# A change to a kernel

A Trainium2 kernel in Tile for eight cores. Each change is traced through the code before it is run; then its result is given, and at the end why.

## The inputs

From the reference program:

~~~python
D_MODEL = 1024
BATCH = 1
SEQ = 512
DEPTH = 2
PLE_DIM = 256
GRID_W = 64
EPS = 1e-6
ROPE_THETA = 10000.0
HA = 4
DH_A = 64
DV_A = 2 * DH_A
WIDTH_A = HA * DV_A
QBLK = 128
CB = 512
CONV_W = 31
HC = 8
DC = 64
WIDTH_C = HC * DC
NA_KR = 8
NA_KC = 16
D_FF = int(math.ceil(8 * D_MODEL / 3 / 256) * 256)
COLS = [
    HA * 2 * DH_A,
    HA * 2 * DH_A,
    WIDTH_A,
    2 * CB,
    WIDTH_C,
    WIDTH_C,
    WIDTH_C,
    3 * D_MODEL,
]
SPLITS = list(np.cumsum(COLS)[:-1].tolist())
D_IN = int(sum(COLS))
kernel_name = "hybrid_diffattn_conformer_natten_block"
_drawn_inputs = setup_float32
def setup_float32(seed: int = 0) -> dict:
    key = jax.random.key(0)
    ks = iter(jax.random.split(key, 32))
    L, D = DEPTH, D_MODEL
    def nrm(shape, scale):
        return jax.random.normal(next(ks), shape, jnp.float32) * scale
    def gain(shape):
        return 1.0 + nrm(shape, 0.02)
    return {
        "x": nrm((BATCH, SEQ, D), 1.0),
        "p": nrm((DEPTH, BATCH, SEQ, PLE_DIM), 1.0),
        "norm_mix": gain((L, D)),
        "w_in": nrm((L, D, D_IN), D ** -0.5),
        "lam_q1": nrm((L, DH_A), 0.1),
        "lam_k1": nrm((L, DH_A), 0.1),
        "lam_q2": nrm((L, DH_A), 0.1),
        "lam_k2": nrm((L, DH_A), 0.1),
        "subln_g": gain((L, DV_A)),
        "conv_w": nrm((L, CONV_W, 1, CB), CONV_W ** -0.5),
        "conv_b": nrm((L, CB), 0.02),
        "cln_g": gain((L, CB)),
        "cln_b": nrm((L, CB), 0.02),
        "rpb": nrm((L, HC, 2 * NA_KR - 1, 2 * NA_KC - 1), 0.02),
        "w_br_a": nrm((L, WIDTH_A, D), WIDTH_A ** -0.5),
        "w_br_b": nrm((L, CB, D), CB ** -0.5),
        "w_br_c": nrm((L, WIDTH_C, D), WIDTH_C ** -0.5),
        "w_o": nrm((L, D, D), D ** -0.5),
        "norm_ffn": gain((L, D)),
        "w_ffn_gate": nrm((L, D, D_FF), D ** -0.5),
        "w_ffn_up": nrm((L, D, D_FF), D ** -0.5),
        "w_ffn_down": nrm((L, D_FF, D), D_FF ** -0.5),
        "norm_ple": gain((L, D)),
        "w_ple_in": nrm((L, PLE_DIM, D), PLE_DIM ** -0.5),
        "w_ple_gate": nrm((L, D, D), D ** -0.5),
        "norm_final": gain((D,)),
    }
def setup_float32(seed=0):
    import zlib
    import numpy as np
    out = dict(_drawn_inputs(seed))
    spreads = {}
    factors = {'norm_mix': 2.743,
     'subln_g': 5.781,
     'conv_b': 3.297,
     'cln_g': 5.805,
     'cln_b': 6.187,
     'rpb': 8.0,
     'norm_ffn': 3.454,
     'norm_ple': 8.0,
     'norm_final': 2.804}
    for name, (base, spread) in spreads.items():
        noise = np.random.default_rng([zlib.crc32(name.encode()), seed]).standard_normal(out[name].shape)
        drawn = base * np.exp(spread * noise) if base else spread * noise
        out[name] = __import__('jax').numpy.asarray(drawn.astype(out[name].dtype))
    for name, factor in factors.items():
        out[name] = (out[name] * factor).astype(out[name].dtype)
    return out
def setup_inputs():
    return {k: jnp.asarray(v).astype(jnp.bfloat16) for k, v in setup_float32(0).items()}
~~~

## The kernel

This version passes the check below. Parts that the changes do not touch are left out, as marked.

~~~python
import math
import numpy as np
import ml_dtypes
import concourse.bass as bass
from concourse import mybir
L, S, D, FF = 2, 512, 1024, 2816
F = 352
EPS = 1e-6
CORES = ("core_a", "core_b", "hbm")
# ... lines 10 to 15 stand in the diff
GROUP = [list(range(8))]
HALF = 256
def input_shard_spec():
    return {
# ... lines 20 to 38 left out
C2 = 0.37524426
def _constants():
    bf = ml_dtypes.bfloat16
    tok = np.arange(S)
# ... lines 43 to 46 left out
    ident = np.eye(128)
    rot = np.zeros((128, 128))
    for m in range(128):
        if m % 64 < 32:
            rot[m + 32, m] = -1.0
# ... lines 52 to 57 left out
    i2 = np.concatenate([np.eye(64), np.eye(64)], 0)
    mask = np.zeros((128, 3, 8, 32))
    for kind, (j, c0) in enumerate(((0, 0), (1, 8), (3, 32))):
        for wi in range(16):
            w = 16 * j + wi
            cs = min(max(w - 8, 0), 48)
# ... lines 64 to 66 left out
    cb = np.concatenate([ident, rot, col, i2, mask.reshape(128, 768)], 1).astype(bf)
# ... lines 68 to 71 left out
    cf = np.concatenate([ident * C2, rot, np.ones((128, 128))], 1).astype(np.float32)
    return cb, hot.astype(bf).reshape(16, 1024), tab, cf
def kernel(tc, ins, outs):
    nc = tc.nc
    cb_np, hot_np, tab_np, cf_np = _constants()
    cb_d = nc.inline_tensor(cb_np, name="cb")
    hot_d = nc.inline_tensor(hot_np, name="hot")
    tab_d = nc.inline_tensor(tab_np, name="tab")
    cf_d = nc.inline_tensor(cf_np, name="cf")
# ... lines 81 to 83 left out
    par = pid % 2
    pools = []
    def pool(name, bufs, space=None):
        cm = tc.sbuf_pool(name=name, bufs=bufs) if space is None else (
            tc.psum_pool(name=name, bufs=bufs) if space == "psum" else
            tc.tile_pool(name=name, bufs=bufs, space=bass.MemoryType.DRAM))
        pools.append(cm)
        return cm.__enter__()
    cst = pool("cst", 1)
    wts = pool("wts", 1)
    rcv = pool("rcv", 1)
    wk = pool("wk", 2)
    ps = pool("ps", 1, "psum")
    dr = pool("dr", 1, "dram")
    def mm(name, shape=None, dt=F32):
        return ps.tile(shape or [128, 512], dt, name=name, tag="mm", bufs=5)
    def tpt(name, shape, dt=BF):
        return ps.tile(shape, dt, name=name, tag="tp", bufs=2)
    def stt(name, shape):
        return ps.tile(shape, F32, name=name, tag="st", bufs=1)
    nc.scalar.preload_act_table_set("exp_and_others")
    xg_ = ins["x"][0].rearrange("(r w) d -> w r d", w=64)
# ... lines 106 to 121 stand in the diff
    loads = []
    NFREE = 27
    def load(out, in_):
        d = nc.sync.dma_start(out=out, in_=in_)
        loads.append(d)
        if len(loads) > NFREE:
            tc.add_manual_dep(d.ins, loads[-3].ins.name, mybir.DependencyInfo(
                mybir.DependencyClass.Sync, mybir.DependencyReason.DATA), reason="loads in flight")
    win, wbra, wbc, wo, wg, wu, wd, wpi, wpg = ([None] * L for _ in range(9))
# ... lines 131 to 133 left out
    PACK = {"a": ("ag", 0), "g": ("ag", 64), "qc": ("qkc", 0), "kc": ("qkc", 64), "vc": ("vv", 0), "v": ("vv", 64)}
    def load_win(l, names):
        w = ins["w_in"][l]
        win[l] = win[l] or {}
        for nm, c0, off, n in SEGS:
            if nm not in names:
                continue
            pk, o = PACK.get(nm, (nm, 0))
            if pk not in win[l]:
                win[l][pk] = wts.tile([128, 8, 192 if pk == "vv" else 128], BF, name=f"w_{pk}{l}", tag=f"w_{pk}")
            t = win[l][pk]
            width = 512 if c0 < 4096 else 1024
            wv = w[:, c0:c0 + width].rearrange("(k p) c -> p k c", p=128)
            for a in range(n // 64):
                b = 8 // (n // 64)
                load(out=t[:, a * b:(a + 1) * b, o:o + n], in_=wv[:, a * b:(a + 1) * b, bass.ds(off, n)])
    MIXSEGS = ("k", "q", "a", "g", "qc", "kc", "vc", "v")
    GATESEGS = ("g0", "g1", "g2")
# ... lines 152 to 161 stand in the diff
        wgu = wts.tile([128, 2, 8, F], BF, name=f"wgu{l}", tag="wgu")
        wg[l] = wgu[:, 0]
        wu[l] = wgu[:, 1]
        for a in range(4):
            for b, nm in enumerate(("w_ffn_gate", "w_ffn_up")):
                load(out=wgu[:, b, 2 * a:2 * a + 2], in_=ins[nm][l].rearrange("(k p) c -> p k c", p=128)[:, 2 * a:2 * a + 2])
        wd[l] = wts.tile([128, 3, D], BF, name=f"wd{l}", tag="wd")
# ... lines 169 to 175 stand in the diff
    def load_p(l):
        t = cst.tile([128, 4, 256], BF, name=f"prow{l}", tag="prow")
        pv = ins["p"][l, 0].rearrange("(r w) d -> w r d", w=64)
        for i in range(4):
            load(out=t[:, i, :], in_=pv[16 * i:16 * i + 16])
# ... lines 181 to 192 stand in the diff
        nc.sync.dma_start(out=tab[:, a], in_=tab_d[:, a, :])
    load_win(0, ("qc", "kc", "vc", "v"))
    cwr = cst.tile([16, L, 128], BF, name="cwr")
    nc.vector.memset(cwr[:], 0.0)
    for l in range(L):
        w = ins["conv_w"][l].rearrange("t a c -> (t a c)")
# ... lines 199 to 202 left out
    g.dma_start(out=pad[:, 16:16 + 465], in_=ins["rpb"][:, 0].rearrange("l a b -> l (a b)"))
    shf = cst.tile([16, L, 15, 48], BF, name="shf")
    for l in range(L):
        pbase = pad[l, :]
        g.dma_start(out=shf[:, l], in_=bass.AP(pbase.tensor, pbase.offset, [[1, 16], [31, 15], [1, 48]]))
    hot = cst.tile([16, 8, 128], BF, name="hot")
    g.dma_start(out=hot[:].rearrange("p a b -> p (a b)"), in_=hot_d[:, :])
    g.dma_start(out=rows[8:9, :], in_=ins["norm_mix"][1:2, bass.ds(pid * 128, 128)])
    g.dma_start(out=rows[9:11, :], in_=ins["norm_ffn"][:, :])
    g.dma_start(out=rows[11:13, :], in_=ins["norm_ple"][:, :])
    g.dma_start(out=rows[13:14, :], in_=ins["norm_final"][:].rearrange("(a b) -> a b", a=1))
    g.dma_start(out=rows[14:16, :], in_=ins["subln_g"][:, :])
    g.dma_start(out=rows[16:18, 0:64], in_=ins["conv_b"][:, :])
    g.dma_start(out=rows[18:20, 0:64], in_=ins["cln_g"][:, :])
    g.dma_start(out=rows[20:22, 0:64], in_=ins["cln_b"][:, :])
    for i, nm in enumerate(("lam_q1", "lam_k1", "lam_q2", "lam_k2")):
        g.dma_start(out=rows[22 + 2 * i:24 + 2 * i, 0:64], in_=ins[nm][:, :])
# ... lines 220 to 226 stand in the diff
        nc.vector.tensor_scalar(out=y[:].bitcast(I32), in0=v.bitcast(I32), scalar1=-0.5, scalar2=1597463007.0,
                                op0=ALU.mult, op1=ALU.add)
        if n == 1:
            nc.vector.scalar_tensor_tensor(out=t[:], in0=y[:], scalar=v, in1=y[:], op0=ALU.mult, op1=ALU.mult)
        else:
# ... lines 232 to 241 stand in the diff
    nc.vector.tensor_copy(vec0[:], vp[:])
    ssl = cst.tile([128, 4], F32, name="ssl")
    def row_square(i):
        jk = wk.tile([128, D], BF, name="jk", tag="dee")
        nc.scalar.activation(jk[:], xrow[:, i, :], ACTF.Square, accum_out=ssl[:, i:i + 1])
# ... lines 247 to 260 stand in the diff
    rs0 = rsqrt_s(ssl[:], 4, "x0")
    def bcast(rs, i0, nm):
        bp = stt("bp", [128, HALF])
        for i in range(2):
            nc.tensor.matmul(bp[:, 128 * i:128 * i + 128], lhsT=rs[:, i0 + i:i0 + i + 1].to_broadcast([128, 128]),
                             rhs=identf, start=True, stop=True)
        rb = wk.tile([128, HALF], F32, name="rb_" + nm, tag="rb", bufs=5)
        nc.scalar.copy(rb[:], bp[:])
        return rb
    xres = cst.tile([128, S], F32, name="xres")
    def setup_res():
        xp = tpt("xp", [128, S])
        for i in range(4):
            nc.tensor.transpose(xp[:, 128 * i:128 * i + 128], xrow[:, i, bass.ds(pid * 128, 128)], ident)
        nc.scalar.copy(xres[:], xp[:])
    zp = cst.tile([128, 544], BF, name="zp")
    nc.vector.memset(zp[:], 0.0)
    an = []
    for j in range(4):
        wdt = 256 if j in (0, 3) else 384
        t = cst.tile([128, wdt], BF, name=f"an{j}")
        if wdt == 384:
            nc.gpsimd.memset(t[:], 0.0)
        an.append(t)
    vec = cst.tile([128, 32], F32, name="vec")
    nlam = cst.tile([128, 2], F32, name="nlam")
    subg = cst.tile([128, 2], F32, name="subg")
    gfin = cst.tile([128, 1], F32, name="gfin")
    hgb = cst.tile([64, 4], F32, name="hgb")
    def setup_small():
# ... lines 291 to 297 stand in the diff
        nc.tensor.matmul(lp[:], lhsT=onesf[0:64, :], rhs=prod[:], start=True, stop=True)
        le = cst.tile([128, 4], F32, name="le")
        nc.scalar.activation(le[:], lp[:], ACTF.Exp)
        nc.vector.tensor_tensor(out=nlam[:], in0=le[:, 2:4], in1=le[:, 0:2], op=ALU.subtract)
        nc.vector.tensor_scalar(out=gfin[:], in0=vec[:, 13:14], scalar1=C2, scalar2=None, op0=ALU.mult)
        nc.vector.tensor_scalar(out=hgb[:], in0=vec[0:64, 18:22], scalar1=0.5, scalar2=None, op0=ALU.mult)
        for l in range(L):
            li = 0.8 - 0.6 * math.exp(-0.3 * l)
            nc.vector.tensor_scalar(out=nlam[:, l:l + 1], in0=nlam[:, l:l + 1], scalar1=-li, scalar2=None, op0=ALU.add)
            nc.vector.tensor_scalar(out=subg[:, l:l + 1], in0=vec[:, 14 + l:15 + l], scalar1=(1.0 - li) * C2, scalar2=None, op0=ALU.mult)
    cdiag, bm = [None] * L, [None] * L
    def setup_mixers(l):
        cp = tpt("cp", [128, 16])
        nc.tensor.transpose(cp[:], cwr[:, l, :], ident[0:16, 0:16])
        cw = cst.tile([128, 16], BF, name=f"cw{l}")
        nc.vector.tensor_copy(cw[:], cp[:])
        dg = cst.tile([128, 16, 64], BF, name=f"dg{l}")
        nc.gpsimd.tensor_tensor(out=dg[:], in0=i2.unsqueeze(1).to_broadcast([128, 16, 64]),
                                in1=cw[:].unsqueeze(2).to_broadcast([128, 16, 64]), op=ALU.mult)
        cdiag[l] = dg
        bp = mm("bt", [128, 8, 48])
        for r in range(8):
            nc.tensor.matmul(bp[:], lhsT=hot[:, r, :], rhs=shf[:, l, r:r + 8, :], start=(r == 0), stop=(r == 7))
        t = cst.tile([128, 3, 8, 32], BF, name=f"bm{l}")
        for kind, o in enumerate((16, 8, 0)):
            nc.vector.tensor_tensor(out=t[:, kind], in0=bp[:, :, o:o + 32], in1=mask[:, kind], op=ALU.add)
        bm[l] = t
    pin = [None] * L
    def ple_in(l):
        pT = wk.tile([128, 2, S], BF, name="pT", tag="dee")
        for k in range(2):
            tp = mm("ptp", [128, S], BF)
            for i in range(4):
                nc.tensor.transpose(tp[:, 128 * i:128 * i + 128], prow[l][:, i, 128 * k:128 * k + 128], ident)
            nc.scalar.copy(pT[:, k, :], tp[:])
        pp = mm("pp")
        for k in range(2):
            nc.tensor.matmul(pp[:], lhsT=wpi[l][:, k, :], rhs=pT[:, k, :], start=(k == 0), stop=(k == 1))
# ... lines 336 to 350 stand in the diff
    cc = coll.__enter__()
    def gather(key, src, pat="R p f -> S p R f", how="repeat", dst=None):
        dst = R[key][:] if dst is None else dst
        sem = cc.sems[semof[key]]
        inc = cc.remote_dma_broadcast_einops(dst, src, remote_sem=sem, **{how: pat})
        cc.wait_inc(sem, inc, acquire=[dst])
    def hs(h):
        return slice(HALF * h, HALF * h + HALF)
    def sigm(out, t, v):
        nc.vector.scalar_tensor_tensor(out=out, in0=t, scalar=1.0, in1=v, op0=ALU.add, op1=ALU.mult)
    def send_main(key, l, h, gvec):
        xgb = wk.tile([128, HALF], BF, name="xgb", tag="xgb")
        nc.vector.tensor_scalar(out=xgb[:], in0=xres[:, hs(h)], scalar1=gvec, scalar2=None, op0=ALU.mult)
        gather((key, l, h), xgb[:])
    def send_stats(key, l, h):
        sq = wk.tile([128, HALF], BF, name="sq", tag="sq")
        nc.scalar.activation(sq[:], xres[:, hs(h)], ACTF.Square)
        sp = stt("sp", [128, 2])
        for i in range(2):
            nc.tensor.matmul(sp[:, i:i + 1], lhsT=sq[:, 128 * i:128 * i + 128], rhs=onecol, start=True, stop=True)
# ... lines 371 to 379 stand in the diff
        if anchor is not None:
            after(red, anchor)
        return rsqrt_s(v[:], 2, key)
# ... lines 383 to 415 stand in the diff
            else:
                self.RS[h] = rs0[:, 2 * h:2 * h + 2]
                self.RB[h] = bcast(rs0, 2 * h, "x0")
# ... lines 419 to 431 stand in the diff
            nc.vector.tensor_tensor(out=t2[:], in0=rp[:], in1=sinv, op=ALU.mult)
            nc.vector.tensor_tensor(out=dst, in0=t1[:], in1=t2[:], op=ALU.add)
        def krot(self, h):
            self.rope(self.kb[h], HALF, tab[:, 0, hs(h)], tab[:, 1, hs(h)], self.kr[:, hs(h)])
        def qrot(self, h):
# ... lines 437 to 443 stand in the diff
            nc.scalar.activation(sg[:], tn[64:128, :], ACTF.Tanh, scale=0.5)
            zf = wk.tile([64, HALF], BF, name="zf", tag="zf")
            sigm(zf[:], sg[:], tn[0:64, :])
            for dup in range(2):
                zv = zp[64 * dup:64 * dup + 64, 15 - dup:15 - dup + 512].rearrange(
                    "p (r w) -> p w r", w=64)[:, 32 * h:32 * h + 32, :]
                zs_ = zf[:].rearrange("p (w r) -> p w r", r=8)
                if dup == 0:
                    nc.vector.tensor_copy(zv, zs_)
# ... lines 453 to 459 stand in the diff
            nc.vector.tensor_tensor(out=self.qk[:, 1, hs(h)], in0=t[64:128, :], in1=rb[64:128, :], op=ALU.mult)
        def v(self, h, i):
            t = mm("vp_", [128, 192])
# ... lines 463 to 475 stand in the diff
            l = self.l
            cvp = mm("cvp", [64, S])
            for i in range(16):
                nc.tensor.matmul(cvp[:], lhsT=cdiag[l][:, i, :], rhs=zp[:, 2 * i:2 * i + S], start=(i == 0), stop=(i == 15))
            self.z2 = z2 = wk.tile([64, S], F32, name="z2", tag="z2", bufs=1)
            self.zs = zs = wk.tile([128, S], BF, name="zs", tag="zs", bufs=1)
            nc.scalar.activation(z2[:].rearrange("p (w r) -> p w r", r=8), cvp[:].rearrange("p (r w) -> p w r", w=64),
                                 ACTF.Identity, bias=vec[0:64, 16 + l:17 + l], scale=0.5)
            nc.vector.tensor_copy(zs[0:64, :], z2[:])
            nc.scalar.activation(zs[64:128, :], z2[:], ACTF.Square)
        def cstat(self):
            sp = stt("csp", [128, 4, 2])
            for i in range(4):
                nc.tensor.matmul(sp[:, i, :], lhsT=self.zs[:, 128 * i:128 * i + 128], rhs=sel2, start=True, stop=True)
            sv = wk.tile([128, 4, 2], F32, name="csv", tag="csv", bufs=1)
# ... lines 491 to 497 stand in the diff
            after(red, anchor)
            cv = wk.tile([128, 4], F32, name="cv", tag="cv", bufs=1)
            nc.vector.tensor_tensor(out=cv[:], in0=ct[:, 0, :], in1=ct[:, 0, :], op=ALU.mult)
            nc.vector.tensor_tensor(out=cv[:], in0=ct[:, 1, :], in1=cv[:], op=ALU.subtract)
# ... lines 502 to 508 stand in the diff
            for a in range(2):
                for i in range(2):
                    nc.tensor.matmul(rp_[:, a, 128 * i:128 * i + 128],
                                     lhsT=self.cyb[:, a, 2 * h + i:2 * h + i + 1].to_broadcast([128, 64]),
                                     rhs=identf, start=True, stop=True)
# ... lines 514 to 522 stand in the diff
                self.ys[h] = wk.tile([128, 384], BF, name="ysend", tag="ysend")
            return self.ys[h]
        def nscore(self, h):
            l, qk = self.l, self.qk
            sp_ = mm("nsp", [128, 2, 256])
            c0s = (0, 8, 24, 32)
            for jj in range(2):
                j = 2 * h + jj
                kind = (0, 1, 1, 2)[j]
                nc.tensor.matmul(sp_[:, jj, :], lhsT=ident, rhs=bm[l][:, kind].rearrange("p r c -> p c r"),
                                 start=True, stop=False)
                last = nc.tensor.matmul(sp_[:, jj, :], lhsT=qk[:, 0, 128 * j:128 * j + 128],
                                 rhs=qk[:, 1, 8 * c0s[j]:8 * c0s[j] + 256], start=False, stop=True)
            nm = wk.tile([128, 2], F32, name="nm", tag="nm")
            nc.vector.tensor_reduce(out=nm[:], in_=sp_[:], axis=AX.X, op=ALU.max, negate=True)
            sm = wk.tile([128, 2], F32, name="sm", tag="sm")
            ee = wk.tile([128, 2, 256], BF, name="ee", tag="ee")
            for jj in range(2):
                nc.scalar.activation(ee[:, jj, :], sp_[:, jj, :], ACTF.Exp, bias=nm[:, jj:jj + 1],
# ... lines 542 to 551 left out
        def nT(self, j):
            ch = self.CH[j]
            tp = tpt("ntp", [128, len(ch), 128])
            for a in range(len(ch)):
                nc.tensor.transpose(tp[:, a, :], an[j][:, 128 * a:128 * a + 128], ident)
            self.nn[j] = at = wk.tile([128, 3, 128], BF, name="nat", tag="nat")
            nc.vector.tensor_copy(at[:, 0:len(ch), :], tp[:])
        def nAV(self, j):
            ch = self.CH[j]
            if j % 2 == 0:
                self.yo = mm("yo", [64, HALF])
            for a, c in enumerate(ch):
                nc.tensor.matmul(self.yo[:, 128 * (j % 2):128 * (j % 2) + 128], lhsT=self.vv[:, c, 0:64],
# ... lines 565 to 567 left out
        def dscore(self, h):
            sm = wk.tile([128, 2], F32, name="dsm", tag="dsm")
            nm = wk.tile([128, 2], F32, name="dnm", tag="dnm")
            ee = wk.tile([128, 2, 512], BF, name="dee", tag="dee")
            for c in range(2):
# ... lines 573 to 579 stand in the diff
            nc.vector.reciprocal(r1[:], sm[:, 1:2])
            nc.vector.scalar_tensor_tensor(out=r1[:], in0=r1[:], scalar=sm[:, 0:1], in1=nlam[:, self.l:self.l + 1],
                                           op0=ALU.mult, op1=ALU.mult)
            dg = wk.tile([128, 128], BF, name="ddg", tag="ddg")
            nc.vector.tensor_scalar(out=dg[:], in0=ident, scalar1=r1[:], scalar2=None, op0=ALU.mult)
            nc.vector.scalar_tensor_tensor(out=s0[:, 0:1], in0=sm[:, 0:1], scalar=EPS, in1=sm[:, 0:1], op0=ALU.mult, op1=ALU.mult)
            self.dd[h] = (ee, dg, s0)
        def dT(self, h):
            ee, dg, s0 = self.dd[h]
            tp = tpt("dtp", [128, 4, 128], F32)
            for a in range(4):
                ks = slice(128 * a, 128 * a + 128)
                nc.tensor.matmul(tp[:, a, :], lhsT=ee[:, 0, ks], rhs=ident, start=True, stop=False)
                i = nc.tensor.matmul(tp[:, a, :], lhsT=ee[:, 1, ks], rhs=dg[:], start=False, stop=True)
            at = wk.tile([128, 4, 128], BF, name="dat", tag="dat")
            nc.scalar.copy(at[:], tp[:])
            self.dd[h] = (at, s0)
            return i
        def dAV(self, h):
            op = mm("dop", [128, 128])
            for a in range(4):
                i = nc.tensor.matmul(op[:], lhsT=self.dd[h][0][:, a, :], rhs=self.vv[:, a, 64:192], start=(a == 0), stop=(a == 3))
            sq = wk.tile([128, 128], BF, name="dsq", tag="dsq")
            vs = wk.tile([128, 1], F32, name="dvs", tag="dvs")
            nc.scalar.activation(sq[:], op[:], ACTF.Square, accum_out=vs[:])
# ... lines 605 to 611 stand in the diff
            tp2 = tpt("dtp2", [128, 128])
            nc.tensor.transpose(tp2[:], self.dd[h][:], ident)
            nc.scalar.activation(self.ysend(h)[:, 0:128], tp2[:], ACTF.Copy, scale=subg[:, self.l:self.l + 1])
        def send_y(self, h):
            gather(("y", self.l, h), self.ysend(h)[:])
        def branches(self, h, mid=None):
            l, yr = self.l, R["y", self.l, h]
            pa = mm("pa", [128, HALF])
# ... lines 620 to 622 left out
            pb = mm("pb", [128, HALF])
            for k in range(8):
                nc.tensor.matmul(pb[:], lhsT=wbc[l][0:64, k, :], rhs=yr[0:64, k, 128:384], start=(k == 0), stop=(k == 7))
            if mid:
                mid()
            pc = mm("pc", [128, HALF])
            for k in range(8):
                nc.tensor.matmul(pc[:], lhsT=wbc[l][64:128, k, :], rhs=yr[64:128, k, 128:384], start=(k == 0), stop=(k == 7))
            us = []
            for b, pt in enumerate((pa, pb, pc)):
                u = wk.tile([128, HALF], F32, name=f"u{b}", tag="f1", bufs=9)
                sigm(u[:], self.tg[h][:, b, :], pt[:])
                us.append(u)
                if b == 1:
                    nc.vector.tensor_tensor(out=us[0][:], in0=us[0][:], in1=us[1][:], op=ALU.add)
            ms = wk.tile([128, HALF], BF, name="ms", tag="ms")
            nc.vector.tensor_tensor(out=ms[:], in0=us[0][:], in1=us[2][:], op=ALU.add)
            gather(("m", l, h), ms[:])
        def wo(self, h):
            l = self.l
            t = mm("wop", [128, HALF])
            for k in range(8):
                nc.tensor.matmul(t[:], lhsT=wo[l][:, k, :], rhs=R["m", l, h][:, k, :], start=(k == 0), stop=(k == 7))
            nc.vector.scalar_tensor_tensor(out=xres[:, hs(h)], in0=t[:], scalar=0.5, in1=xres[:, hs(h)],
                                           op0=ALU.mult, op1=ALU.add)
            send_main("x2", l, h, vec[:, 9 + l:10 + l])
        def gu(self, h, i):
# ... lines 650 to 665 left out
            th = wk.tile([128, HALF], F32, name="fth", tag="f1", bufs=9)
# ... lines 667 to 669 left out
        def down(self, h, q):
            l = self.l
            if q == 0:
                self.ds = wk.tile([128, 8, HALF], BF, name="dsend", tag="big")
# ... lines 674 to 680 left out
            if q % 2 == 0:
                nc.scalar.copy(self.ds[:, 2 * q:2 * q + 2, :], pd[:])
            else:
                nc.vector.tensor_copy(self.ds[:, 2 * q:2 * q + 2, :], pd[:])
            if q == 3:
                gather(("d", l, h), self.ds[:], "R p S f -> S p R f", "rearrange")
        def x3(self, h):
            l = self.l
            t = mm("dsum", [128, HALF])
            for k in range(8):
                nc.tensor.matmul(t[:], lhsT=ident, rhs=R["d", l, h][:, k, :], start=(k == 0), stop=(k == 7))
            dx = wk.tile([128, HALF], F32, name="dx", tag="f1", bufs=9)
            nc.vector.tensor_tensor(out=dx[:], in0=t[:], in1=self.frs[h][:], op=ALU.mult)
            nc.vector.scalar_tensor_tensor(out=xres[:, hs(h)], in0=dx[:], scalar=0.5, in1=xres[:, hs(h)],
                                           op0=ALU.mult, op1=ALU.add)
            send_main("x3", l, h, vec[:, 11 + l:12 + l])
        def ple(self, h):
            l = self.l
            t = mm("pgp", [128, HALF])
            for k in range(8):
                m = nc.tensor.matmul(t[:], lhsT=wpg[l][:, k, :], rhs=R["x3", l, h][:, k, :], start=(k == 0), stop=(k == 7))
                if k == 0:
                    rs = rstd_rows("x3", l, h, m)
            rb = bcast(rs, 0, "x3")
            th = wk.tile([128, HALF], F32, name="pth", tag="f1", bufs=9)
            nc.vector.tensor_tensor(out=th[:], in0=t[:], in1=rb[:], op=ALU.mult)
            nc.scalar.activation(th[:], th[:], ACTF.Tanh, scale=0.5)
            sigm(th[:], th[:], pin[l][:, hs(h)])
            nc.vector.tensor_tensor(out=xres[:, hs(h)], in0=xres[:, hs(h)], in1=th[:], op=ALU.add)
            if l + 1 < L:
# ... lines 711 to 735 stand in the diff
    a.krot(0)
    a.ag(0)
    a.qrot(0)
    a.qkc(0)
# ... lines 740 to 743 left out
    for l in range(L):
        a.k(1)
        a.ag(1)
        a.krot(1)
        a.q(1)
# ... lines 749 to 759 stand in the diff
            a.gate(0, 0)
            setup_res()
        a.crows(anchor)
        a.dT(0)
# ... lines 764 to 789 left out
        if l == 0:
            load_win(1, GATESEGS)
            load_p(1)
            load_mid(1)
        a.wo(0)
        a.branches(1, lambda: send_stats("x2", l, 0))
# ... lines 796 to 812 left out
        else:
            a.gu(1, 2)
            a.x3(0)
            a.down(1, 0)
            send_stats("x3", l, 0)
# ... lines 818 to 822 left out
        if l + 1 < L:
            send_stats("x4", l, 0)
        a.down(1, 3)
        if l + 1 < L:
            load_ffn(l + 1)
# ... lines 828 to 831 left out
            b.ag(0)
            b.krot(0)
            a.x3(1)
            b.q(0)
            b.qkc(0)
            send_stats("x3", l, 1)
# ... lines 838 to 841 left out
            a.ple(1)
            b.gate(0, 1)
            b.gate(0, 2)
            send_stats("x4", l, 1)
# ... lines 846 to 854 stand in the diff
    order.__exit__(None, None, None)
    coll.__exit__(None, None, None)
    for cm in reversed(pools):
        cm.__exit__(None, None, None)
~~~

## The check

Each version is built for the chip and then run in the instruction-level simulator with its race detector on. The run must end, and the outputs must be finite and agree with the reference within bounds. A version can fail by a data race, a semaphore race, a deadlock, NaN or inf, wrong values, a read of memory that it has not written, or a refusal by the build. The simulator fills memory that was never written with NaN and refuses most reads of bytes that still belong to an earlier tile. Tile gives a tile its slot at its first write; tiles of one tag take their slots in the order in which the code first writes them, while other ready work may be reordered; a deadlock over slots is found when the kernel is built.

## Change 1, to the kernel above

~~~diff
--- before.py
+++ after.py
@@ -10,6 +10,7 @@
 BF = mybir.dt.bfloat16
 I32 = mybir.dt.int32
 F32 = mybir.dt.float32
+FR = mybir.dt.float32r
 ACTF = mybir.ActivationFunctionType
 ALU = mybir.AluOpType
 AX = mybir.AxisListType
@@ -106,16 +107,11 @@
     xrow = wts.tile([128, 4, D], BF, name="xrow", tag="wd")
     rows0 = cst.tile([8, 128], BF, name="rows0")
     nc.scalar.dma_start(out=rows0[:], in_=ins["norm_mix"][0].rearrange("(k p) -> k p", p=128))
+    idt = cst.tile([128, 128], BF, name="idt")
+    nc.sync.dma_start(out=idt[:], in_=cb_d[:, 0:128])
+    ident = idt[:]
     for i in range(4):
         (nc.sync if i % 2 == 0 else nc.scalar).dma_start(out=xrow[:, i, :], in_=xg_[16 * i:16 * i + 16])
-    cb = cst.tile([128, cb_np.shape[1]], BF, name="cbt")
-    nc.scalar.dma_start(out=cb[:], in_=cb_d[:, :])
-    ident = cb[:, 0:128]
-    rot = cb[:, 128:256]
-    onecol = cb[:, 256:257]
-    sel2 = cb[:, 258:260]
-    i2 = cb[:, 260:324]
-    mask = cb[:, 324:324 + 768].rearrange("p (t r c) -> p t r c", t=3, r=8)
     rows = cst.tile([32, 128], BF, name="rows")
     nc.gpsimd.memset(rows[:], 0.0)
     g = nc.gpsimd
@@ -152,10 +148,10 @@
     def load_mid(l):
         wbra[l] = wts.tile([128, 4, 128], BF, name=f"wbra{l}")
         load(out=wbra[l][:], in_=ins["w_br_a"][l].rearrange("(k p) c -> p k c", p=128))
-        wbc[l] = wts.tile([128, 8, 128], BF, name=f"wbc{l}")
+        wbc[l] = wts.tile([128, 8, 128], BF, name=f"wbc{l}", tag=f"wbc{l}")
         load(out=wbc[l][0:64], in_=ins["w_br_b"][l].rearrange("(k p) c -> p k c", p=64))
         load(out=wbc[l][64:128], in_=ins["w_br_c"][l].rearrange("(k p) c -> p k c", p=64))
-        wo[l] = wts.tile([128, 8, 128], BF, name=f"wo{l}")
+        wo[l] = wts.tile([128, 8, 128], BF, name=f"wo{l}", tag=f"wo{l}")
         for a in range(2):
             load(out=wo[l][:, 4 * a:4 * a + 4], in_=ins["w_o"][l].rearrange("(k p) c -> p k c", p=128)[:, 4 * a:4 * a + 4])
     def load_ffn(l):
@@ -169,7 +165,7 @@
         for a in range(2):
             load(out=wd[l][:, a, :], in_=ins["w_ffn_down"][l][128 * a:128 * a + 128, :])
         load(out=wd[l][0:96, 2, :], in_=ins["w_ffn_down"][l][256:352, :])
-        wpg[l] = wts.tile([128, 8, 128], BF, name=f"wpg{l}")
+        wpg[l] = wts.tile([128, 8, 128], BF, name=f"wpg{l}", tag=f"wpg{l}")
         for a in range(2):
             load(out=wpg[l][:, 4 * a:4 * a + 4], in_=ins["w_ple_gate"][l].rearrange("(k p) c -> p k c", p=128)[:, 4 * a:4 * a + 4])
     prow = {}
@@ -181,12 +177,19 @@
         prow[l] = t
         wpi[l] = wts.tile([128, 2, 128], BF, name=f"wpi{l}")
         load(out=wpi[l][:], in_=ins["w_ple_in"][l].rearrange("(k p) c -> p k c", p=128))
-    cf = cst.tile([128, 384], F32, name="cft")
-    load_win(0, ("k", "q"))
-    nc.sync.dma_start(out=cf[:], in_=cf_d[:, :])
-    identf = cf[:, 0:128]
-    rotf = cf[:, 128:256]
-    onesf = cf[:, 256:384]
+    cfr = cst.tile([128, 384], FR, name="cft")
+    load_win(0, ("k",))
+    cb = cst.tile([128, cb_np.shape[1] - 128], BF, name="cbt")
+    nc.sync.dma_start(out=cb[:], in_=cb_d[:, 128:])
+    onecol = cb[:, 128:129]
+    sel2 = cb[:, 130:132]
+    i2 = cb[:, 132:196]
+    mask = cb[:, 196:196 + 768].rearrange("p (t r c) -> p t r c", t=3, r=8)
+    load_win(0, ("q",))
+    nc.sync.dma_start(out=cfr[:].bitcast(F32), in_=cf_d[:, :])
+    identf = cfr[:, 0:128]
+    rotf = cfr[:, 128:256]
+    onesf = cfr[:, 256:384]
     load_win(0, ("a", "g"))
     tab = cst.tile([128, 2, S], F32, name="tabt")
     for a in range(2):
@@ -220,7 +223,6 @@
     load_win(0, GATESEGS)
     load_mid(0)
     load_p(0)
-    load_ffn(0)
     def rsqrt_s(v, n, nm, col=False):
         y = wk.tile([128, n], F32, name=f"y_{nm}", tag=f"nwy{n}", bufs=3)
         t = wk.tile([128, n], F32, name=f"t_{nm}", tag=f"nwt{n}", bufs=3)
@@ -232,10 +234,26 @@
             nc.vector.tensor_tensor(out=t[:], in0=y[:], in1=y[:], op=ALU.mult)
             nc.vector.tensor_tensor(out=t[:], in0=t[:], in1=v, op=ALU.mult)
         nc.vector.scalar_tensor_tensor(out=t[:], in0=t[:], scalar=-3.33538471, in1=t[:], op0=ALU.add, op1=ALU.mult)
-        nc.vector.scalar_tensor_tensor(out=y[:], in0=t[:], scalar=5.00031777, in1=y[:], op0=ALU.add, op1=ALU.mult)
-        return y
+        r = wk.tile([128, n], FR, name=f"r_{nm}", tag=f"nwr{n}", bufs=4)
+        nc.vector.scalar_tensor_tensor(out=r[:], in0=t[:], scalar=5.00031777, in1=y[:], op0=ALU.add, op1=ALU.mult)
+        return r
     order = tc.manual_schedule(engines={mybir.EngineType.PE})
     order.__enter__()
+    B = {("cs", 0): rcv.tile([128, 8, 8], F32, name="r_cs")}
+    for h in range(2):
+        B["y", h] = rcv.tile([128, 8, 384], BF, name=f"r_y{h}")
+        B["m", h] = rcv.tile([128, 8, HALF], BF, name=f"r_m{h}")
+        B["d", h] = rcv.tile([128, 8, HALF], BF, name=f"r_d{h}")
+        for st in ("x2", "x3", "x4"):
+            B[st, h] = rcv.tile([128, 8, HALF], BF, name=f"r_{st}{h}")
+            B[st + "s", h] = rcv.tile([128, 8, 2], F32, name=f"r_{st}s{h}")
+    keys = list(B)
+    def after(ins, anchor):
+        tc.add_manual_dep(ins.ins, anchor.ins.name, mybir.DependencyInfo(
+            mybir.DependencyClass.Sync, mybir.DependencyReason.DATA), reason="not before the data is due")
+    def behind(ins, earlier):
+        tc.add_manual_dep(ins.ins, earlier.ins.name, mybir.DependencyInfo(
+            mybir.DependencyClass.NoSync, mybir.DependencyReason.DATA), reason="issue order")
     vp = tpt("vp0", [128, 8])
     nc.tensor.transpose(vp[:], rows0[:], ident[0:8, 0:8])
     vec0 = cst.tile([128, 8], F32, name="vec0")
@@ -247,14 +265,24 @@
     row_square(0)
     row_square(1)
     hi = wk.tile([128, 8, S], BF, name="hi", tag="big")
-    lo = wk.tile([128, 8, S], BF, name="lo", tag="big")
+    xa = wts.tile([128, 5, S], FR, name="xa", tag="wgu")
+    xb = wk.tile([128, 3, S], FR, name="xb", tag="big")
+    xf = []
     for k in range(8):
         tp = mm("xt", [128, S], BF)
         for i in range(4):
             nc.tensor.transpose(tp[:, 128 * i:128 * i + 128], xrow[:, i, 128 * k:128 * k + 128], ident)
         nc.scalar.activation(hi[:, k, :], tp[:], ACTF.Copy, scale=vec0[:, k:k + 1])
-        nc.vector.scalar_tensor_tensor(out=lo[:, k, :], in0=tp[:], scalar=vec0[:, k:k + 1], in1=hi[:, k, :],
-                                       op0=ALU.mult, op1=ALU.subtract)
+        xk = xa[:, k, :] if k < 5 else xb[:, k - 5, :]
+        cut = nc.vector.tensor_scalar(out=xk, in0=tp[:], scalar1=vec0[:, k:k + 1], scalar2=None, op0=ALU.mult)
+        xf.append(xk)
+    wf = {}
+    for nm, tags in (("k", ("wo1", "wbc1")), ("q", ("wpg1", "pin"))):
+        wf[nm] = []
+        for i, tg in enumerate(tags):
+            t = (cst if tg == "pin" else wts).tile([128, 4, 128], FR, name=f"wf_{nm}{i}", tag=tg)
+            behind(nc.vector.tensor_copy(t[:], win[0][nm][:, 4 * i:4 * i + 4, :]), cut)
+            wf[nm] += [t[:, j, :] for j in range(4)]
     row_square(2)
     row_square(3)
     nc.vector.tensor_scalar(out=ssl[:], in0=ssl[:], scalar1=1.0 / D, scalar2=EPS, op0=ALU.mult, op1=ALU.add)
@@ -291,7 +319,7 @@
         vp = tpt("vp", [128, 32])
         nc.tensor.transpose(vp[:], rows[:], ident[0:32, 0:32])
         nc.vector.tensor_copy(vec[:], vp[:])
-        prod = cst.tile([64, 4], F32, name="prod")
+        prod = cst.tile([64, 4], FR, name="prod")
         nc.vector.tensor_tensor(out=prod[:, 0:2], in0=vec[0:64, 22:24], in1=vec[0:64, 24:26], op=ALU.mult)
         nc.vector.tensor_tensor(out=prod[:, 2:4], in0=vec[0:64, 26:28], in1=vec[0:64, 28:30], op=ALU.mult)
         lp = stt("lp", [128, 4])
@@ -336,15 +364,6 @@
         t = cst.tile([128, S], F32, name=f"pin{l}", tag="pin")
         nc.scalar.mul(t[:], pp[:], 0.5)
         pin[l] = t
-    B = {("cs", 0): rcv.tile([128, 8, 8], F32, name="r_cs")}
-    for h in range(2):
-        B["y", h] = rcv.tile([128, 8, 384], BF, name=f"r_y{h}")
-        B["m", h] = rcv.tile([128, 8, HALF], BF, name=f"r_m{h}")
-        B["d", h] = rcv.tile([128, 8, HALF], BF, name=f"r_d{h}")
-        for st in ("x2", "x3", "x4"):
-            B[st, h] = rcv.tile([128, 8, HALF], BF, name=f"r_{st}{h}")
-            B[st + "s", h] = rcv.tile([128, 8, 2], F32, name=f"r_{st}s{h}")
-    keys = list(B)
     semof = {(k[0], l, k[1]): i + l * len(keys) for l in range(L) for i, k in enumerate(keys)}
     R = {(k[0], l, k[1]): B[k] for l in range(L) for k in keys}
     coll = tc.collective(replica_groups=GROUP, shared_outs=[B[k][:] for k in keys], sems=len(semof))
@@ -371,9 +390,6 @@
         sv = wk.tile([128, 2], F32, name="sv", tag="sv")
         nc.vector.tensor_scalar(out=sv[:], in0=sp[:], scalar1=EPS / 8, scalar2=None, op0=ALU.add)
         gather((key + "s", l, h), sv[:])
-    def after(ins, anchor):
-        tc.add_manual_dep(ins.ins, anchor.ins.name, mybir.DependencyInfo(
-            mybir.DependencyClass.Sync, mybir.DependencyReason.DATA), reason="not before the data is due")
     def rstd_rows(key, l, h, anchor=None):
         v = wk.tile([128, 2], F32, name="vst", tag="vst")
         red = nc.vector.tensor_reduce(out=v[:], in_=R[key + "s", l, h][:].rearrange("p r f -> p f r"), axis=AX.X, op=ALU.add)
@@ -383,33 +399,34 @@
     class Layer:
         def __init__(self, l):
             self.l = l
-            FD = F32 if l == 0 else BF
+            FD = FR
             self.FD = FD
-            self.qk = wk.tile([64, 2, S], BF, name="qk", tag="qk", bufs=1)
+            self.qk = wk.tile([64, 2, S], FR, name="qk", tag="qk", bufs=1)
             self.kr = wk.tile([128, S], FD, name=f"kr{l}", tag="kr", bufs=1)
             self.qr = wk.tile([128, 2, 128], FD, name=f"qr{l}", tag="qr", bufs=1)
             self.vv = wk.tile([128, 4, 192], BF, name="vv", tag="vv", bufs=1)
             if l == 0:
                 self.hT = [hi[:, :, hs(h)] for h in range(2)]
-                self.hL = [lo[:, :, hs(h)] for h in range(2)]
             else:
                 self.hT = [R["x4", l - 1, h] for h in range(2)]
             self.RB, self.RS = [None] * 2, [None] * 2
             self.tg, self.ys, self.kb, self.qb, self.frs = ([None] * 2 for _ in range(5))
             self.dd, self.nn = {}, {}
-        def proj(self, wt, h, nm, sl=slice(None), n=HALF, both=False):
-            t = mm(nm, [128, n])
-            parts = [self.hT[h]] + ([self.hL[h]] if both and self.l == 0 else [])
-            for a, ht in enumerate(parts):
-                for k in range(8):
-                    i = nc.tensor.matmul(t[:], lhsT=wt[:, k, :], rhs=ht[:, k, sl], start=(a == 0 and k == 0),
-                                         stop=(a == len(parts) - 1 and k == 7))
-                    if a == 0 and k == 0:
-                        self.first = i
+        def proj(self, nm, h, sl=None, n=HALF):
+            t = mm(nm + "p", [128, n])
+            o = HALF * h if self.l == 0 else 0
+            cols = bass.ds(par * 128 + o, 128) if sl else slice(o, o + HALF)
+            exact = self.l == 0 and nm in wf
+            wt = wf[nm] if exact else win[self.l][nm]
+            for k in range(8):
+                rhs = xf[k][:, cols] if exact else hi[:, k, cols] if self.l == 0 else self.hT[h][:, k, cols]
+                i = nc.tensor.matmul(t[:], lhsT=wt[k] if exact else wt[:, k, :], rhs=rhs, start=(k == 0), stop=(k == 7))
+                if k == 0:
+                    self.first = i
             return t
         def k(self, h):
             l = self.l
-            t = self.proj(win[l]["k"], h, "kp", both=True)
+            t = self.proj("k", h)
             if l > 0:
                 self.RS[h] = rstd_rows("x4", l - 1, h, self.first)[:]
                 self.RB[h] = bcast(self.RS[h], 0, "x4")
@@ -419,13 +436,13 @@
             self.kb[h] = kb = wk.tile([128, HALF], self.FD, name=f"kb{l}", tag="kb")
             nc.vector.tensor_tensor(out=kb[:], in0=t[:], in1=self.RB[h][:], op=ALU.mult)
         def q(self, h):
-            t = self.proj(win[self.l]["q"], h, "qp", bass.ds(par * 128, 128), 128, both=True)
+            t = self.proj("q", h, True, 128)
             self.qb[h] = qb = wk.tile([128, 128], self.FD, name=f"qb{self.l}", tag="qb")
             nc.vector.scalar_tensor_tensor(out=qb[:], in0=t[:], scalar=0.125, in1=self.RB[h][:, bass.ds(par * 128, 128)],
                                            op0=ALU.mult, op1=ALU.mult)
         def rope(self, kb, n, cosv, sinv, dst):
             rp = mm("ropeps", [128, n])
-            nc.tensor.matmul(rp[:], lhsT=rotf if self.l == 0 else rot, rhs=kb[:], start=True, stop=True)
+            nc.tensor.matmul(rp[:], lhsT=rotf, rhs=kb[:], start=True, stop=True)
             t1 = wk.tile([128, n], F32, name="t1", tag="f1", bufs=9)
             nc.vector.tensor_tensor(out=t1[:], in0=kb[:], in1=cosv, op=ALU.mult)
             t2 = wk.tile([128, n], F32, name="t2", tag="f1", bufs=9)
@@ -437,7 +454,7 @@
             o = bass.ds(par * 128 + HALF * h, 128)
             self.rope(self.qb[h], 128, tab[:, 0, o], tab[:, 1, o], self.qr[:, h, :])
         def ag(self, h):
-            t = self.proj(win[self.l]["ag"], h, "agp")
+            t = self.proj("ag", h)
             tn = wk.tile([128, HALF], F32, name="tn", tag="f1", bufs=9)
             nc.vector.tensor_tensor(out=tn[:], in0=t[:], in1=self.RB[h][:], op=ALU.mult)
             sg = wk.tile([64, HALF], F32, name="sg", tag="f1", bufs=9)
@@ -453,7 +470,7 @@
                 else:
                     nc.scalar.copy(zv, zs_)
         def qkc(self, h):
-            t = self.proj(win[self.l]["qkc"], h, "qkc")
+            t = self.proj("qkc", h)
             rb = self.RB[h]
             nc.vector.scalar_tensor_tensor(out=self.qk[:, 0, hs(h)], in0=t[0:64, :], scalar=0.125, in1=rb[0:64, :],
                                            op0=ALU.mult, op1=ALU.mult)
@@ -463,13 +480,13 @@
             for k in range(8):
                 nc.tensor.matmul(t[:], lhsT=self.hT[h][:, k, 128 * i:128 * i + 128], rhs=win[self.l]["vv"][:, k, :],
                                  start=(k == 0), stop=(k == 7))
-            nc.vector.tensor_scalar(out=self.vv[:, 2 * h + i, :], in0=t[:], scalar1=self.RS[h][:, i:i + 1], scalar2=C2,
+            nc.vector.tensor_scalar(out=self.vv[:, 2 * h + i, :], in0=t[:], scalar1=self.RS[h][:, i:i + 1].bitcast(F32), scalar2=C2,
                                     op0=ALU.mult, op1=ALU.mult)
         def gate(self, h, b):
             if b == 0:
                 self.tg[h] = wk.tile([128, 3, HALF], F32, name="tg", tag="tg")
             tg = self.tg[h]
-            t = self.proj(win[self.l][f"g{b}"], h, "gp")
+            t = self.proj(f"g{b}", h)
             nc.vector.tensor_tensor(out=tg[:, b, :], in0=t[:], in1=self.RB[h][:], op=ALU.mult)
             nc.scalar.activation(tg[:, b, :], tg[:, b, :], ACTF.Tanh, scale=0.5)
         def conv(self):
@@ -491,7 +508,7 @@
             nc.vector.tensor_copy(sv[:], sp[:])
             gather(("cs", self.l, 0), sv[:].rearrange("p a b -> p (a b)"))
         def crows(self, anchor):
-            self.cyb = cyb = wk.tile([128, 2, 4], F32, name="cyb", tag="cyb", bufs=1)
+            self.cyb = cyb = wk.tile([128, 2, 4], FR, name="cyb", tag="cyb", bufs=1)
             ct = wk.tile([128, 2, 4], F32, name="ct", tag="ct", bufs=1)
             red = nc.vector.tensor_reduce(out=ct[:], in_=R["cs", self.l, 0][:].rearrange("p r (i a) -> p a i r", a=2),
                                           axis=AX.X, op=ALU.add)
@@ -502,7 +519,7 @@
             nc.vector.tensor_scalar(out=cv[:], in0=cv[:], scalar1=0.0, scalar2=EPS, op0=ALU.max, op1=ALU.add)
             cy = rsqrt_s(cv[:], 4, "cv")
             nc.vector.tensor_copy(cyb[:, 0, :], cy[:])
-            nc.vector.tensor_tensor(out=cyb[:, 1, :], in0=cy[:], in1=ct[:, 0, :], op=ALU.mult)
+            self.rows_done = nc.vector.tensor_tensor(out=cyb[:, 1, :], in0=cy[:], in1=ct[:, 0, :], op=ALU.mult)
         def ctail(self, h):
             l = self.l
             rp_ = mm("crs", [64, 2, HALF])
@@ -514,9 +531,10 @@
             zc = wk.tile([64, HALF], F32, name="zc", tag="f1", bufs=9)
             nc.vector.tensor_tensor(out=zc[:], in0=self.z2[:, hs(h)], in1=rp_[:, 0, :], op=ALU.mult)
             nc.vector.tensor_tensor(out=zc[:], in0=zc[:], in1=rp_[:, 1, :], op=ALU.subtract)
-            nc.scalar.activation(zc[:], zc[:], ACTF.Identity, bias=hgb[:, 2 + l:3 + l], scale=hgb[:, l:l + 1])
             th = wk.tile([64, HALF], F32, name="th", tag="f1", bufs=9)
-            nc.scalar.activation(th[:], zc[:], ACTF.Tanh)
+            nc.scalar.activation(th[:], zc[:], ACTF.Tanh, bias=hgb[:, 2 + l:3 + l], scale=hgb[:, l:l + 1])
+            nc.vector.tensor_scalar(out=zc[:], in0=zc[:], scalar1=hgb[:, l:l + 1], scalar2=hgb[:, 2 + l:3 + l],
+                                    op0=ALU.mult, op1=ALU.add)
             sigm(self.ysend(h)[0:64, 128:384], th[:], zc[:])
         def ysend(self, h):
             if self.ys[h] is None:
@@ -573,7 +591,9 @@
                 sp_ = mm("dsp")
                 nc.tensor.matmul(sp_[:], lhsT=self.qr[64 * c:64 * c + 64, h, :], rhs=self.kr[64 * c:64 * c + 64, :],
                                  start=True, stop=True)
-                nc.vector.tensor_reduce(out=nm[:, c:c + 1], in_=sp_[:], axis=AX.X, op=ALU.max, negate=True)
+                red = nc.vector.tensor_reduce(out=nm[:, c:c + 1], in_=sp_[:], axis=AX.X, op=ALU.max, negate=True)
+                if h == 1:
+                    behind(red, self.rows_done)
                 nc.scalar.activation(ee[:, c, :], sp_[:], ACTF.Exp, bias=nm[:, c:c + 1], accum_out=sm[:, c:c + 1])
             s0 = wk.tile([128, 2], F32, name="ds0", tag="ds0")
             r1 = wk.tile([128, 1], F32, name="dr1", tag="dr1")
@@ -605,7 +625,7 @@
             nc.vector.scalar_tensor_tensor(out=vs[:], in0=vs[:], scalar=1.0 / 128, in1=self.dd[h][1][:, 0:1], op0=ALU.mult, op1=ALU.add)
             rd = rsqrt_s(vs[:], 1, "dr")
             on = wk.tile([128, 128], BF, name="on", tag="on")
-            nc.vector.tensor_scalar(out=on[:], in0=op[:], scalar1=rd[:], scalar2=None, op0=ALU.mult)
+            nc.vector.tensor_scalar(out=on[:], in0=op[:], scalar1=rd[:].bitcast(F32), scalar2=None, op0=ALU.mult)
             self.dd[h] = on
             return i
         def dT2(self, h):
@@ -711,25 +731,29 @@
                 send_main("x4", l, h, vec[:, 8:9])
         def final(self, h):
             l = self.l
-            send_stats("x4", l, h)
             xgb = wk.tile([128, HALF], BF, name="xgf", tag="xgb")
             nc.vector.tensor_scalar(out=xgb[:], in0=xres[:, hs(h)], scalar1=gfin[:], scalar2=None, op0=ALU.mult)
-            self.tp = mm("ftp", [128, 2, 128], BF)
+            tp = mm("ftp", [128, 2, 128], BF)
             for i in range(2):
-                m = nc.tensor.transpose(self.tp[:, i, :], xgb[:, 128 * i:128 * i + 128], ident)
-        def final2(self, h, anchor=None):
-            l = self.l
-            rr = rstd_rows("x4", l, h, anchor)
+                nc.tensor.transpose(tp[:, i, :], xgb[:, 128 * i:128 * i + 128], ident)
+            send_stats("x4", l, h)
             fo = wk.tile([128, 2, 128], BF, name="fo", tag="fo")
-            nc.vector.tensor_scalar(out=fo[:, 0, :], in0=self.tp[:, 0, :], scalar1=rr[:, 0:1], scalar2=None, op0=ALU.mult)
-            nc.scalar.activation(fo[:, 1, :], self.tp[:, 1, :], ACTF.Copy, scale=rr[:, 1:2])
+            nc.vector.tensor_copy(fo[:], tp[:])
             fr = R["x4", l, h][:].rearrange("p k f -> p (k f)").rearrange("p (i k c) -> p i k c", i=2, k=8)
             gather(("x4", l, h), fo[:], "R p i c -> S p i R c", dst=fr)
+            self.fr = fr
+        def final2(self, h):
+            rr = rstd_rows("x4", self.l, h)
+            fr = self.fr.rearrange("p i k c -> p i (k c)")
             ov = outs[0][0].rearrange("(r w) d -> w r d", w=64)
-            fr = fr.rearrange("p i k c -> p i (k c)")
             for i in range(2):
+                fn = wk.tile([128, D], BF, name="fn", tag="dee")
+                if i == 0:
+                    nc.vector.tensor_scalar(out=fn[:], in0=fr[:, i, :], scalar1=rr[:, i:i + 1].bitcast(F32), scalar2=None, op0=ALU.mult)
+                else:
+                    nc.scalar.activation(fn[:], fr[:, i, :], ACTF.Copy, scale=rr[:, i:i + 1].bitcast(F32))
                 b = 32 * h + 16 * i
-                (nc.sync if i == 0 else nc.scalar).dma_start(out=ov[b:b + 16], in_=fr[:, i, :])
+                (nc.sync if i == 0 else nc.scalar).dma_start(out=ov[b:b + 16], in_=fn[:])
     a = Layer(0)
     a.k(0)
     a.q(0)
@@ -749,11 +773,12 @@
         a.conv()
         a.qrot(1)
         a.qkc(1)
+        a.cstat()
         a.dscore(0)
-        a.cstat()
         a.v(1, 0)
         a.v(1, 1)
         if l == 0:
+            load_ffn(0)
             load_win(1, MIXSEGS)
         anchor = a.nscore(0)
         if l == 0:
@@ -846,9 +871,9 @@
             a = b
         else:
             a.final(0)
-            a.final2(0)
             a.x3(1)
             send_stats("x3", l, 1)
+            a.final2(0)
             a.ple(1)
             a.final(1)
             a.final2(1)
~~~

### Trace

1. Hunks in order.
 - `FR` is defined as float32r.
 - `idt` (256 B) is split off `cb`, and the column offsets are shifted.
 - Tags are named for `wbc`, `wo` and `wpg`.
 - `cft` becomes FR, and `cb` loads on sync between "k" and "q".
 - `load_ffn(0)` moves into the loop.
 - `rsqrt_s` writes a new `nwr{n}` tile (FR, bufs 4).
 - `B`, `keys` and `after` move up, and `behind` is new.
 - `lo` gives way to `xa` (tag `wgu`), `xb` (tag `big`) and the `wf` tiles (tags `wo1`, `wbc1`, `wpg1`, `pin`).
 - `prod`, `qk`, `kr`, `qr` and `cyb` are FR, and `proj` is rewritten.
 - `rows_done` orders the reduce of `dscore(1)`.
 - `ctail` folds its affine into the Tanh.
 - `final` gathers before scaling, and `final2` scales into `fn` (tag `dee`).
 - `cstat` moves ahead of `dscore(0)`.

2. Constants. The old views 256, 258, 260 and 324 become 128, 130, 132 and 196 after `cb_d[:, 128:]`, each exactly 128 lower. The width is `cb_np.shape[1] - 128`, so `mask` still ends at the last column, 196 + 768 = 964. `ident` comes from `cb_d[:, 0:128]`, which is the identity block. All are written by DMA ahead of the reads Tile tracks.

3. Are any matmuls left with one FR operand and one of another type?
 - `bcast`: `rs` is the FR `r`, `identf` is FR. Its printed callers pass `rs0` or the result of `rstd_rows`, both returned by `rsqrt_s`.
 - `rope`: `rotf` with `kb` of `self.FD = FR`, now in both layers.
 - `dscore`: `qr` and `kr`, both FR. `lp`: `onesf` with `prod`, both FR. `ctail`: `cyb` with `identf`, both FR.
 - `proj` exact: `wf` with `xf`, both FR; otherwise BF with BF.
 - `nscore`: `ident` with `bm` are both BF, then `qk` with `qk` are both FR. The two matmuls of one group differ in type but both add fp32 into PSUM, the first with `start=True`.
 
 No mixed pair is printed. The `gu` body is left out, so its use of `rs` is not visible.

4. Is the float32r data legal where it is produced? `xk`, `wf`, `r`, `prod`, `kb`, `qb`, `qk` and `cyb` are written by VectorE with an FR output. The constants enter as `nc.sync.dma_start(out=cfr[:].bitcast(F32), in_=cf_d[:, :])`. The Trainium skill's DMA page says a float32r destination always counts as a cast and casts are for GpSimd only; with the bitcast both sides are float32, so the sync queue is legal. Whether the builder demands a rounding producer for `cfr` the Trainium skill does not say; this stays a residual risk. Per-partition scalars in `v`, `dAV` and `final2` are bitcast to F32.

5. Does `wf` fit its slots? `[128, 4, 128]` FR is 4·128·4 = 2048 B. `wbc`, `wo` and `wpg` are 8·128·2 = 2048 B, and `pin` is 512·4 = 2048 B: no growth. `xa` is 5·512·4 = 10240 B against `wgu` 2·8·352·2 = 11264 B. `xb` is 6144 B against `big` 8192 B. Real growth is `qk` by 2048 B and `nwr` by a few hundred bytes, which is small.

6. Could a borrowed slot deadlock?
 - `xa` is first written in the setup loop and last read by `q(1)` of layer 0. `load_ffn(0)` now stands after `a.v(1, 1)`, so `wgu0` asks for the slot second, and PE passes `k(1)` and `q(1)` without needing it.
 - `wd0` waits for `xrow`, whose last reader is `setup_res`, written after the load. The sync queue stalls there. `setup_res` follows `nscore(0)` and `gate(0, 0)` on PE, whose weights were queued by the earlier `load_win(0, GATESEGS)`. Nothing in front of `setup_res` needs a load behind `wd0`, so it drains.
 - `wo1` and `wbc1` are asked for in `load_mid(1)`, and `wpg1` in `load_ffn(1)`, all after `q(1)`.
 - `pin` is asked for by `ple_in(0)`, whose call is on an unprinted line. It reads `prow` and `wpi` from the late `load_p(0)`. Its place cannot be read, so this order stays unproved rather than faulty.

7. `proj` indices. Layer 0, h = 0, `k`: `cols` is 0:256 of `xf[0]`, `xa[:, 0, :]`. At k = 5 it is `xb[:, 0, :]`, and at k = 7 `xb[:, 2, :]`. For `q` with h = 1, `cols` is `bass.ds(par * 128 + 256, 128)`, at most 384 to 512, inside S. In layer 1, o = 0, so `cols` lies within the 256 of `R["x4", 0, h]`. `wf["k"]` lists eight entries, four per tile, matching `win[0]["k"][:, k, :]`. Names "ag", "qkc" and "g0" match the keys stored in `win`.

8. Does `behind` make a cycle? `cut` is the k = 7 VectorE write, and the copies behind it are also VectorE. `rows_done` is set in `crows`. The printed calls before `a.crows(anchor)` include only `dscore(0)`, and `if h == 1` skips it there, so `dscore(1)` falls in the omitted lines after `crows`. `rows_done` depends on the "cs" gather and on `nscore(0)`'s last matmul, neither of which waits on `dscore(1)`. The chain runs one way, and every core sends "cs" before it.

9. Are the `nwr` slots enough? For n = 4, `rs0` is held and one `cv` per layer follows: three in all. For n = 2, `RS[0]` and `RS[1]` of layer 1 are held to `v`, while "x2" and "x3" rows are short-lived, inside 4. The previous result lived in `nwy` with 3, so the pressure falls.

10. `ctail`. The Tanh reads `zc` with scale `hgb[:, l]` and bias `hgb[:, 2 + l]`, then VectorE rewrites `zc` by the same affine. The rewrite follows a tracked read, and `sigm` sees both. The values equal the old ones.

11. `final`. `fo[p, i, c]` is token p of block i, unscaled. It lands at `fr[p, i, k, c]`, with k the source rank. `final2` multiplies `fr[:, i, :]` by `rr[:, i]`, the same token's factor, since `sp[:, i]` has tokens on partitions. Scaling after the gather commutes, with one extra bf16 rounding. `self.fr` of h = 0 is consumed before `final(1)` resets it. Could a remote write meet a late reader of layer 0's "x4"? A core sends it only after x2 and d exchanges of layer 1, to which each peer contributes after its projections.

12. `fn` is 1024·2 = 2048 B, equal to `dee`. Two slots serve four tiles; the third waits for the first output DMA, which needs nothing later. `rstd_rows` of `final2(0)` waits on stats that each core sends in `final(0)`, before its own wait.

13. Values. The k and q paths leave hi plus lo for one float32r product, and layer 1 moves from bf16 to float32r rotation and scores. The Trainium skill does not state float32r's mantissa, but layer 1 was bf16 here before, so a large loss in layer 0 is unlikely.

14. Weighing. No certain fault appears. The remaining risks are a builder rule on the bitcast `cfr` load, and the unprinted place of `ple_in(0)` against the `pin` slot. The riskiest new access is `wgu0` over `xa`, closed by `load_ffn(0)` standing after `a.v(1, 1)`. The forecast is that the version will pass.

Verdict before the run: it passes the check (chance of passing: 77 in 100).

### Result

The version passed the check.

## Why change 1 passed

A near version deadlocked:

~~~text
concourse.bass_interp.DeadlockException: Deadlock detected!
Tile xt_287 (needed by I-288, InstMatmult from kernel.py::275) is waiting for a slot of tag 'mm' of pool 'ps' (bufs=5); all of that tag's slots are held by xt_252, xt_259, xt_266, xt_273, xt_280.
Tile xa_250 (needed by I-258, InstTensorScalarPtr from kernel.py::278) is waiting for a slot of tag 'wgu' of pool 'wts' (bufs=1); all of that tag's slots are held by wgu0_203.
Tile wd0_212 (needed by I-213, InstDMACopy from kernel.py::121) is waiting for a slot of tag 'wd' of pool 'wts' (bufs=1); all of that tag's slots are held by xrow_119.
[cut]
~~~

From that version to this one:

~~~diff
--- before.py
+++ after.py
@@ -224,5 +224,4 @@
     load_mid(0)
     load_p(0)
-    load_ffn(0)
     def rsqrt_s(v, n, nm, col=False):
         y = wk.tile([128, n], F32, name=f"y_{nm}", tag=f"nwy{n}", bufs=3)
@@ -780,4 +779,5 @@
         a.v(1, 1)
         if l == 0:
+            load_ffn(0)
             load_win(1, MIXSEGS)
         anchor = a.nscore(0)
~~~

`xa` (`tag="wgu"`) borrows the slot of `wgu0`; the message gives `wgu` one buffer. The load must therefore be written after the borrower's first write, and nothing on the way to the borrower's last read may wait for it. `xa` holds `xf[0]` to `xf[4]`; its last readers are `k(1)` and `q(1)` of layer 0. `load_ffn(0)` now stands after `a.v(1, 1)`, below both, so `xa` gets the slot first and `wgu0` waits for reads that PE reaches without it.

The near version differs only in calling `load_ffn(0)` right after `load_p(0)`, above the setup loop. Its message follows: `xa_250` waits for `wgu`, held by `wgu0_203`. The VectorE `cut` write into `xa` cannot start, so the `xt` tiles are not released: five fill `mm`, and `xt_287` waits. `wgu0` would be freed only by FFN matmuls, which stand later in the manual PE order. `wd0_212` waiting for `xrow_119` is likely a consequence, since the blocked transposes and `setup_res` still read `xrow`.

The deciding rule is the stated check: tiles of one tag are first written in code order. The near version built no program.

The trace in hindsight. The forecast was right. Step 6 decided it: `wgu0` asks second, and `xa`'s last reader, `q(1)`, needs nothing from it. Step 11 is false in "with one extra bf16 rounding": both versions round into `xgb` and once more after scaling (formerly `fo`, now `fn`); the transpose and `tensor_copy` into `fo` keep bf16 values, so the count is unchanged. Step 10's "The values equal the old ones" holds only up to rounding: the `zc` that `sigm` reads came from the ScalarE affine, which the Trainium skill gives as one fused multiply-add, and now comes from a VectorE multiply followed by an add. Step 6's `ple_in(0)` order and step 8's omitted `dscore(1)` rested on left-out lines. Step 13's "a large loss in layer 0 is unlikely" was a guess, as layer 0's rotation and scores were F32 before. The pass settles those orders in this build, the bitcast `cfr` load of step 4 for the builder, and the precision within the check's bounds. How float32r behaves on a chip: not run.

To carry over. When a temporary tile borrows the tag of a single-buffered weight whose readers stand later in the manual PE order, check that the weight's load is written below the temporary's first write, and that in-order PE work reaches the temporary's last reader without that weight or any load made to wait for it. `wd0` over `xrow` shows that the load may stand above the last reader: it is written before `setup_res` and only waits.
